# A change to a kernel

A Trainium2 kernel in raw Bass. Each change is traced through the code before it is run; then its result is given, and at the end why.

## The inputs

From the reference program:

~~~python
D_MODEL = 1024
BATCH = 1
SEQ = 512
DEPTH = 1
DEC_BATCH = 8
DEC_SEQ = 1
PAST_LEN = 4096
PAGE_SIZE = 128
MLA_HEADS = 8
MLA_NOPE = 64
MLA_ROPE = 32
MLA_V = 64
KV_RANK = 128
ROPE_THETA = 10000.0
FOX_HEADS = 8
FOX_DIM = 64
D_MIX = MLA_HEADS * MLA_V + FOX_HEADS * FOX_DIM
Q_BLOCK = 128
SPLITS = (MLA_HEADS * MLA_NOPE, MLA_HEADS * MLA_ROPE, KV_RANK, MLA_ROPE,
          FOX_HEADS * FOX_DIM, FOX_HEADS * FOX_DIM, FOX_HEADS * FOX_DIM, FOX_HEADS)
D_IN_PROJ = MLA_HEADS * (MLA_NOPE + MLA_ROPE) + KV_RANK + MLA_ROPE + 3 * FOX_HEADS * FOX_DIM + FOX_HEADS
PEER_HEADS = 8
PEER_KEYS = 128
PEER_EXPERTS = PEER_KEYS * PEER_KEYS
PEER_DKEY = 256
PEER_TOPK = 16
PEER_BLOCK = 128
NORM_EPS = 1e-6
NEG_INF = -1e30
kernel_name = 'hybrid_mla_fox_peer_step'
~~~

## The kernel

This version passes the check below. Parts that the changes do not touch are left out, as marked.

~~~python
from contextlib import ExitStack
import numpy as np
import concourse.bass as bass
from concourse import mybir
ALU = mybir.AluOpType
ACT = mybir.ActivationFunctionType
AX = mybir.AxisListType
F32 = mybir.dt.float32
U32 = mybir.dt.uint32
I32 = mybir.dt.int32
P = 128
D = 1024
DC = D // P
T = 512
NB = T // P
BD = 8
PAST = 4096
PAGE = 128
NPG = PAST // PAGE
H = 8
NOPE = 64
RP = 32
VD = 64
R = 128
# ... lines 25 to 28 left out
WIN = 2472
PHEADS = 8
NHP = 2 * PHEADS
# ... lines 32 to 34 left out
S_MLA = float(KM) ** -0.5
# ... lines 36 to 41 stand in the diff
GS = 456
C_ID, C_MASK, C_TRI, C_ONES, C_COS, C_SIN, C_DIM, C_IOTA, C_END = 0, 128, 256, 384, 512, 592, 672, 706, 722
E_HM, E_BT, E_B, E_VE, E_PAR, E_MOD, E_END = 0, 256, 384, 392, 1416, 1418, 1420
def build(nc, x_prompt, x_sample, w_in, w_k, w_v, w_kT, w_o, w_q, sub_keys, gains, g_cols, g_ffn, consts, dec_consts,
          pages, page_rows, kt_pool, kpe_pool, vn_pool, logf_pool, peer_u, peer_v,
          y_prompt, y_sample, lat_p, kpe_p, fk_p, fv_p, lf_p, lat_s, kpe_s, fk_s, fv_s, lf_s):
    ctx = ExitStack()
    with ctx:
        def sb(name, shape, dt=F32):
            return ctx.enter_context(nc.sbuf_tensor(name, shape, dt))
        def sem(name):
            return ctx.enter_context(nc.semaphore(name))
# ... lines 54 to 63 left out
        win = part(0, DC * WIN).rearrange("p (c n) -> p c n", c=DC)
# ... lines 65 to 75 left out
        xnT = part(172, D).rearrange("p (c t) -> p c t", c=DC)
        wk = part(176, 512)
        wv = part(178, 512)
# ... lines 79 to 81 left out
        wq = part(0, DC * 2048).rearrange("p (c n) -> p c n", c=DC)
        wo = part(64, DC * D).rearrange("p (c n) -> p c n", c=DC)
        qpT = part(128, NHP * P).rearrange("p (g t) -> p g t", g=NHP)
        skT = part(136, NHP * P).rearrange("p (g k) -> p g k", g=NHP)
        sc = part(160, 3 * NHP * P).rearrange("p (i g k) -> p i g k", i=3, g=NHP)
# ... lines 87 to 96 left out
        dcon = part(77, E_END)
# ... lines 98 to 106 left out
        wo_s = part(16, DC * D).rearrange("p (c n) -> p c n", c=DC)
        WQ_S = [160, 168, 176, 0, 8, 48, 56, 144]
# ... lines 109 to 114 stand in the diff
        xTs = part(91, 64).rearrange("p (c t) -> p c t", c=DC)
        qTs = part(91.25, 128).rearrange("p (g t) -> p g t", g=NHP)
        wvs = part(68, 512)
        xs2 = part(64, D)[0:BD, :]
# ... lines 119 to 123 left out
        lgf = dsm[:, 320:352]
# ... lines 125 to 130 stand in the diff
        gf = sb("gf", [P, D])
        con = sb("con", [P, C_END])
        gs = sb("gs", [P, GS])
        gT = sb("gT", [P, 2 * DC])
        ssa = sb("ssa", [P, 4])
        ssv = sb("ssv", [P, 34])
# ... lines 137 to 147 left out
        idxT = sb("idxT", [P, P], U32)
# ... lines 149 to 152 left out
        topi = sb("topi", [P, NHP, TOPK], U32)
        topf = sb("topf", [P, NHP, TOPK])
        mrep = sb("mrep", [P, 256])
        oneh = mrep
        cand = topi[:, :, :].rearrange("p a b -> p (a b)").bitcast(F32)
        bpos = sb("bpos", [P, 3, TOPK], U32)
# ... lines 159 to 168 stand in the diff
        x_in = sem("x_in")
# ... lines 170 to 173 left out
        rows_out = sem("rows_out")
        s_rows = sem("s_rows")
# ... lines 176 to 178 left out
        xn_done = sem("xn_done")
        tr_ps = sem("tr_ps")
        xnT_done = sem("xnT_done")
        proj_ps = sem("proj_ps")
        sq_done = sem("sq_done")
        ckv_done = sem("ckv_done")
        ckv_ps = sem("ckv_ps")
        ckvT_done = sem("ckvT_done")
        kv_ps = sem("kv_ps")
        v_done = sem("v_done")
        xnT2_done = sem("xnT2_done")
        fz_done = sem("fz_done")
        fexp_done = sem("fexp_done")
        lf_done = sem("lf_done")
        c_ps = sem("c_ps")
        rp_done = sem("rp_done")
        rp_copied = sem("rp_copied")
        qk_done = sem("qk_done")
        qk_ps = sem("qk_ps")
# ... lines 198 to 204 left out
        o_ps = sem("o_ps")
        mx_done = sem("mx_done")
        mixT_done = sem("mixT_done")
        op_ps = sem("op_ps")
        xn2_done = sem("xn2_done")
        q_ps = sem("q_ps")
        q_done = sem("q_done")
        sc_ps = sem("sc_ps")
        sc_done = sem("sc_done")
        gexp_in = sem("gexp_in")
        gexp_out = sem("gexp_out")
        top_done = sem("top_done")
        idx_ps = sem("idx_ps")
        idxT_done = sem("idxT_done")
        g = [sem(f"gathered{i}") for i in range(RING)]
        u_used = sem("u_used")
        v_used = sem("v_used")
# ... lines 222 to 228 left out
        s_mT = sem("s_mT")
        s_h = sem("s_h")
        s_gT = sem("s_gT")
        ssk_in = sem("ssk_in")
        gates_done = sem("gates_done")
        oL_done = sem("oL_done")
        oLT_ps = sem("oLT_ps")
# ... lines 236 to 247 left out
        d_ps = sem("d_ps")
# ... lines 249 to 251 left out
        s_sum = sem("s_sum")
        s_op = sem("s_op")
        s_xn = sem("s_xn")
# ... lines 255 to 260 stand in the diff
        s_xb = sem("s_xb")
# ... lines 262 to 265 left out
        swo_in = sem("swo_in")
        swq_in = sem("swq_in")
# ... lines 268 to 275 left out
        pd_done = sem("pd_done")
# ... lines 277 to 282 stand in the diff
        def _(sp):
# ... lines 284 to 308 stand in the diff
                sp.dma_start(outs[2].rearrange("t (h d) -> t h d", h=H), kf[:, :, 0:FD]).then_inc(rows_out, 16)
                sp.dma_start(outs[3], V[0:n, vb, 512:1024]).then_inc(rows_out, 16)
                sp.dma_start(outs[4], lf[0:n, b, :]).then_inc(rows_out, 16)
                if b == SBLK:
                    sp.dma_start(qs_dram, Qk[0:n, :]).then_inc(s_rows, 16)
# ... lines 314 to 343 stand in the diff
                                       max_val=kt_pool.shape[0] - 1)
# ... lines 345 to 358 left out
            sp.dma_start(sqd[0:BD, 0, :], vs_dram).then_inc(v_in, 16)
# ... lines 360 to 380 stand in the diff
        @block.gpsimd
        def _(pool):
            def gather(table, index, q):
                pool.indirect_dma_start(ring[:, q % RING, :], None, table,
                                        bass.IndirectOffsetOnAxis(ap=index, axis=0)).then_inc(g[q % RING], 16)
            pool.wait_ge(rows_out, 80 * (NB + 1))
            pool.wait_ge(s_rows, 64)
            for b in range(NB):
                pool.wait_ge(top_done, b + 1)
                if b == 2:
                    pool.wait_ge(lg_in, 1)
                    for i in range(NPG):
                        pool.indirect_dma_start(LG[:, i * P:(i + 1) * P], None, logf_pool,
# ... lines 394 to 403 stand in the diff
                    if k >= RING:
                        pool.wait_ge(v_used, P * b + k - RING + 1)
                    else:
                        pool.wait_ge(u_used, P * (b + 1) + k - RING + 1)
                    gather(peer_v, idxT[:, gcol(k):gcol(k) + 1], 2 * P * b + P + k)
# ... lines 409 to 418 stand in the diff
            def step(ins):
                steps[0] += 1
                ins.then_inc(a_step, 1)
                act.wait_ge(a_step, steps[0])
            def rms(n, k):
                steps[1] += 1
# ... lines 425 to 460 stand in the diff
                nc.scalar.activation(k3[:, :, NOPE:KM], rp9[0:n, 8:9, :].to_broadcast([n, H, RP]),
# ... lines 462 to 468 stand in the diff
                    src = ps[0:kd, QKB[gi], :].rearrange("p (h t) -> p h t", h=4)
                    h0 = 4 * (gi % 4)
                    dst = QT[0:kd, h0:h0 + 4, :] if gi < 4 else KT[0:kd, h0:h0 + 4, b * P:(b + 1) * P]
                    nc.scalar.activation(dst, src, ACT.Copy).then_inc(qk_even, 1)
                w = (b + 1) * P
                def copy_pT(hh):
                    act.wait_ge(pT_ps, 16 * b + hh + 1)
                    if 16 * b + hh >= 2:
                        act.wait_ge(o_ps, 16 * b + hh - 1)
                    nc.scalar.activation(PT[:, hh % 2, 0:w], ps[:, 4 + hh % 2, 0:w],
                                         ACT.Copy).then_inc(pT_done[1], 1)
# ... lines 480 to 500 left out
            for b in range(NB):
                act.wait_ge(h_made, b + 1)
                nc.scalar.activation(xn2[:, b, :], hb[:, :], ACT.Square, accum_out=ssa[:, 3:4]).then_inc(sumsq, 1)
                rms(P, 1)
                act.wait_ge(tr_ps, NB + 1 + NB + b + 1)
                act.wait_ge(h_stored, 16 * (b + 1))
                for i in range(2):
                    last = nc.scalar.activation(hb[:, i * 512:(i + 1) * 512], ps[:, 6 + i, :], ACT.Copy)
# ... lines 509 to 528 stand in the diff
            nc.scalar.activation(qpT8[0:RP], ps[0:RP, 6, 64:128].rearrange("p (c b) -> p c b", c=8),
                                 ACT.Copy).then_inc(d_sb, 1)
            act.sem_inc(sqd_done, 2)
            act.sem_inc(abr_done, 2)
            def gelu(b):
                act.wait_ge(u_used, P * (b + 1))
                nc.scalar.activation(acc[:, :], acc[:, :], ACT.Gelu).then_inc(gelu_done, 1)
            def load_h(b):
# ... lines 537 to 543 stand in the diff
                act.dma_start(y_prompt[b * P:(b + 1) * P, :], hb[:, :]).then_inc(stored, 16)
# ... lines 545 to 594 left out
            act.wait_ge(oLT_ps, 1)
            nc.scalar.activation(oLT, ps[:, 7, 0:P], ACT.Copy).then_inc(s_sum, 1)
            act.wait_ge(dm_done, 1)
            step(nc.scalar.activation(oX[0:BD, 0:512], mxs[0:BD, 0:512], ACT.Square, accum_out=ssa[0:BD, 1:2]))
            nc.scalar.activation(oX[0:BD, 0:512], mxs[0:BD, 512:1024], ACT.Square,
# ... lines 600 to 602 left out
            nc.scalar.activation(mxs[0:BD, :], hs[0:BD, :], ACT.Square, accum_out=ssa[0:BD, 3:4]).then_inc(sumsq, 1)
            rms(BD, 1)
# ... lines 605 to 611 stand in the diff
            nc.scalar.activation(acc[:, 0:BD], acc[:, 0:BD], ACT.Gelu).then_inc(gelu_done, 1)
# ... lines 613 to 615 left out
        def _(dve):
            count = {"step": 0, "rms": 0, "ssq": 0, "sq": 0}
            V_ = nc.vector
            def step(ins):
                count["step"] += 1
                ins.then_inc(v_step, 1)
                dve.wait_ge(v_step, count["step"])
# ... lines 623 to 629 left out
            def rms_of(n, src, dim):
                count["ssq"] += 1
                dve.wait_ge(sumsq, count["ssq"])
# ... lines 633 to 636 left out
            def bc(ap, n, h, d):
# ... lines 638 to 653 stand in the diff
                                            gT[:, 4 * i:4 * i + 4].unsqueeze(2).to_broadcast([P, 4, n]), ALU.mult)
                last.then_inc(xnT_done, 1)
                count["sq"] += 1
                dve.wait_ge(sq_done, count["sq"])
# ... lines 658 to 665 left out
                step(V_.tensor_tensor(fz[0:n, 0, :], ps[0:n, 4, TAIL_F:TAIL], gs[0:n, G_BF:G_BF + H], ALU.add))
# ... lines 667 to 674 stand in the diff
                V_.tensor_scalar(rv[0:n, 8:16], rv[0:n, 8:16], S_FOX, None, ALU.mult)
# ... lines 676 to 693 left out
                step(V_.tensor_tensor(rp9[0:n, :, 0:16], rt[0:n, 0], rt[0:n, 1], ALU.subtract))
# ... lines 695 to 701 stand in the diff
                dve.wait_ge(sq_done, count["sq"])
                step(V_.tensor_reduce(ssv[0:n, 0:8], heads(sq[0:n, 0:512], n), AX.X, ALU.add))
                V_.tensor_scalar(ssv[0:n, 0:8], ssv[0:n, 0:8], 1.0 / NOPE, EPS, ALU.mult, ALU.add).then_inc(rms_in, 1)
                rms(n, 8)
# ... lines 706 to 719 stand in the diff
                    kd = KM if gi % 4 < 2 else KF
# ... lines 721 to 725 left out
                def copy_pT(hh):
                    dve.wait_ge(pT_ps, 16 * b + hh + 1)
                    if 16 * b + hh >= 2:
                        dve.wait_ge(o_ps, 16 * b + hh - 1)
# ... lines 730 to 738 left out
                dve.wait_ge(o_ps, 16 * (b + 1))
                step(V_.reciprocal(rs[:, :], rs[:, :]))
                V_.tensor_tensor(heads(mx[:, 0:512], P), heads(ps[:, 0, :], P), bc(rs[:, 0:8], P, H, VD), ALU.mult)
                V_.tensor_tensor(heads(mx[:, 512:1024], P), heads(ps[:, 1, :], P), bc(rs[:, 8:16], P, H, VD),
                                 ALU.mult).then_inc(mx_done, 1)
# ... lines 744 to 756 stand in the diff
                for i in range(2):
                    last = V_.tensor_tensor(hb[:, i * 512:(i + 1) * 512], ps[:, i, :],
                                            hb[:, i * 512:(i + 1) * 512], ALU.add)
# ... lines 760 to 769 left out
            def top_subkeys(b, scores, lo, hi):
                n = ROWS[b]
                for hp in range(lo, hi):
                    top16(topv[0:n, hp, :], topi[0:n, hp, :], scores(hp), n, P)
            def top_experts(b):
# ... lines 775 to 796 left out
                V_.tensor_copy(eidx[0:n, :], eidf[0:n, :]).then_inc(top_done, 1)
# ... lines 798 to 805 left out
            def scores_of(b):
                return lambda hp: sc[:, b % 3, hp, :]
# ... lines 808 to 814 stand in the diff
# ... lines 815 to 861 left out
            def u_phase(b, between):
                for k in range(SLOTS):
# ... lines 864 to 868 left out
                    V_.tensor_tensor_reduce(ring[:, q % RING, :], ring[:, q % RING, :], xn2[:, b, :], 1.0, 0.0,
                                            ALU.mult, ALU.add, acc[:, k:k + 1]).then_inc(u_used, 1)
# ... lines 871 to 873 left out
                if b:
                    dve.wait_ge(v_used, P * b)
                V_.tensor_copy(Wd, ps[:, 7, 0:P].rearrange("p (j c) -> p j c", j=4)).then_inc(W_done, 1)
            def add_y(b):
                dve.wait_ge(v_used, P * (b + 1))
                dve.wait_ge(h_in, 16 * (b + 1))
                for i in range(2):
                    last = V_.tensor_tensor(hb[:, i * 512:(i + 1) * 512], ps[:, i, :],
# ... lines 882 to 894 stand in the diff
                        15: [decode_queries_2]})
            top_subkeys(1, scores_of(1), 0, 16)
            top_experts(1)
            u_phase(1, {1: [lambda: add_y(0)], 2: [lambda: copy_idxT(1)]})
            top_subkeys(2, scores_of(2), 0, 16)
# ... lines 900 to 982 left out
# ... lines 983 to 1021 stand in the diff
                    for j in range(4):
                        h = 4 * (gi % 2) + j
                        o = (H * KM if fox else 0) + h * kd
                        last = T_.transpose(ps[0:kd, QKB[gi], j * P:(j + 1) * P], src[:, o:o + kd], ident)
                    last.then_inc(qk_ps, 1)
# ... lines 1027 to 1043 left out
                def values(hh):
# ... lines 1045 to 1049 left out
                    last.then_inc(o_ps, 1)
                scores(0)
                for hh in range(16):
                    if hh + 1 < 16:
                        scores(hh + 1)
                    turn(hh)
# ... lines 1056 to 1067 stand in the diff
                                         start=(c == 0), stop=(c == DC - 1))
                last.then_inc(op_ps, 1)
            def route(b):
                pe.wait_ge(xn2_done, b + 1)
                transposes(xn2[:, b, :], (6, 7), P)
                pe.wait_ge(xnT2_done, b + 1)
# ... lines 1074 to 1097 stand in the diff
            def turn_w(b):
# ... lines 1099 to 1111 stand in the diff
                                         ring[:, q % RING, 512 * i:512 * i + 512], start=(c == 0), stop=(c == 31),
                                         tile_position=(0, 32 * j), skip_group_check=True)
                    last.then_inc(v_used, 1)
# ... lines 1115 to 1121 left out
            last.then_inc(d_ps, 1)
# ... lines 1123 to 1197 left out
            with pe.Fori(0, NPG // 2) as it:
                for s in range(2):
# ... lines 1200 to 1205 left out
                    for par in range(2):
                        pe.wait_ge(k_in[par], pe.snap(it * 128 + (128 * NPG + 64 * s + 64)))
                        pe.sem_inc(p_step, 1)
                        for j in range(4):
                            T_.matmul(ps[32 * j:32 * j + 32, 4 + par, :], pTd[:, s, 32 * j:32 * j + 32],
                                      kbuf[:, par, j, 0:512], start=False, stop=True,
                                      tile_position=(0, 32 * j), skip_group_check=True)
                        for j in range(4):
                            last = T_.matmul(ps[32 * j:32 * j + 32, 6, par * P:(par + 1) * P],
                                             pTd[:, s, 32 * j:32 * j + 32], kbuf[:, par, j, 512:640],
                                             start=False, stop=True, tile_position=(0, 32 * j),
# ... lines 1217 to 1259 stand in the diff
            pe.wait_ge(selT_done, 1)
# ... lines 1261 to 1307 left out
    for row in range(P):
# ... lines 1309 to 1322 left out
    win = np.concatenate([cols[0], cols[4], cols[5], cols[6], cols[1], cols[2], cols[3], cols[7]], axis=1)
    ukv = w_ukv[0].reshape(R, H, NOPE + VD)
    w_k = np.ascontiguousarray(ukv[:, :, :NOPE]).reshape(R, H * NOPE)
    w_v = np.ascontiguousarray(ukv[:, :, NOPE:]).reshape(R, H * VD)
# ... lines 1327 to 1331 left out
    pages = page_table.reshape(4, 2, NPG).transpose(2, 1, 0).reshape(1, -1)
# ... lines 1333 to 1361 left out
~~~

## The check

Each version is built for the chip and then run in the instruction-level simulator with its race detector on. The run must end, and the outputs must be finite and agree with the reference within bounds. A version can fail by a data race, a semaphore race, a deadlock, NaN or inf, wrong values, a read of memory that it has not written, or a refusal by the build. The simulator fills memory that was never written with NaN and refuses most reads of bytes that still belong to an earlier tile.

## Change 1, to the kernel above

~~~diff
--- before.py
+++ after.py
@@ -36,6 +36,7 @@
 S_FOX = float(FD) ** -0.5
 NEG = -1e30
 RING = 8
+U_AHEAD = [8, 3, 3, 2]
 TAIL_QPE, TAIL_CKV, TAIL_KPE, TAIL_F = 0, 256, 384, 416
 TAIL = 424
 G_QN, G_QPE, G_CKV, G_KPE, G_KN, G_FQ, G_FK, G_BF = 0, 64, 96, 224, 256, 320, 384, 448
@@ -109,6 +110,7 @@
         wq_s = [part(k, 2048) for k in WQ_S]
         skT_s = part(152, 2048).rearrange("p (g k) -> p g k", g=NHP)
         oX = part(83, 512)
+        qrow = oX
         oL = part(85, 128)
         oLT = part(85.5, 128)
         mxs = part(87, D)
@@ -125,6 +127,7 @@
         lgi = dsm[:, 352:384].bitcast(U32)
         prow = dsm[:, 384:416].bitcast(I32)
         Wd = W32[:, :, :, :].rearrange("p j c m -> p j (c m)")[:, :, 0:1024:33]
+        SCB = [6, 7, 0, 1]
         QKB = [7, 0, 1, 2, 3, 4, 5, 6]
         hs = part(72, D)
         hb = sb("hb", [P, D])
@@ -159,10 +162,12 @@
         bposf = sb("bposf", [P, 2, TOPK])
         isel = sb("isel", [P, 2, TOPK])
         ptab = sb("ptab", [1, BD * NPG], I32)
+        idxS = sb("idxS", [P, BD], U32)
         ps = ctx.enter_context(nc.psum_tensor("ps", [P, 8, 512], F32))
         ident = con[:, C_ID:C_ID + P]
         const_in = sem("const_in")
-        win_in = sem("win_in")
+        const2_in = sem("const2_in")
+        win_in = [sem(f"win_in{c}") for c in range(DC)]
         wq_in = sem("wq_in")
         wo_in = sem("wo_in")
         sk_in = sem("sk_in")
@@ -255,6 +260,8 @@
         s_tr = sem("s_tr")
         s_xT = sem("s_xT")
         s_q = sem("s_q")
+        s_qr = sem("s_qr")
+        s_qt = sem("s_qt")
         s_qT = sem("s_qT")
         s_sc = sem("s_sc")
         s_u = sem("s_u")
@@ -277,6 +284,7 @@
         block = ctx.enter_context(nc.Block())
         ROWS = [P] * NB + [BD]
         SBLK = NB
+        ORDER = [SBLK] + list(range(NB))
         def gcol(i):
             return 32 * (i % 4) + i // 4
         @block.sync
@@ -284,25 +292,24 @@
             sp.dma_start(con[:, :], consts).then_inc(const_in, 16)
             sp.dma_start(gs[:, :], gains.partition_broadcast(P)).then_inc(const_in, 16)
             sp.dma_start(gT[:, :], g_cols).then_inc(const_in, 16)
-            sp.dma_start(hb[:, :], x_prompt[0:P, :]).then_inc(x_in, 16)
+            sp.dma_start(hb[0:BD, :], x_sample).then_inc(x_in, 16)
             for c in range(DC):
-                sp.dma_start(win[:, c, :], w_in[:, c, :]).then_inc(win_in, 16)
-            sp.dma_start(wk, w_k).then_inc(const_in, 16)
-            sp.dma_start(wv, w_v).then_inc(const_in, 16)
-            sp.dma_start(gf[:, :], g_ffn.partition_broadcast(P)).then_inc(const_in, 16)
-            sp.dma_start(ptab[:, :], pages).then_inc(const_in, 16)
-            for b in range(NB + 1):
+                sp.dma_start(win[:, c, :], w_in[:, c, :]).then_inc(win_in[c], 16)
+            sp.dma_start(wk, w_k).then_inc(const2_in, 16)
+            sp.dma_start(wv, w_v).then_inc(const2_in, 16)
+            sp.dma_start(gf[:, :], g_ffn.partition_broadcast(P)).then_inc(const2_in, 16)
+            sp.dma_start(ptab[:, :], pages).then_inc(const2_in, 16)
+            for t, b in enumerate(ORDER):
                 n = ROWS[b]
-                if b + 1 <= NB:
-                    sp.wait_ge(xn_done, 2 * b + 1)
-                    nx = x_prompt[(b + 1) * P:(b + 2) * P, :] if b + 1 < NB else x_sample
-                    sp.dma_start(hb[0:ROWS[b + 1], :], nx).then_inc(x_in, 16)
+                if t < NB:
+                    sp.wait_ge(xn_done, 2 * t if t else 1)
+                    sp.dma_start(hb[:, :], x_prompt[t * P:(t + 1) * P, :]).then_inc(x_in, 16)
                 outs = ([lat_p[b * P:(b + 1) * P], kpe_p[b * P:(b + 1) * P], fk_p[b * P:(b + 1) * P],
                          fv_p[b * P:(b + 1) * P], lf_p[b * P:(b + 1) * P]] if b < NB
                         else [lat_s, kpe_s, fk_s, fv_s, lf_s])
                 vb = b if b < NB else 0
-                sp.wait_ge(qk_done, b + 1)
-                sp.wait_ge(v_done, 2 * (b + 1))
+                sp.wait_ge(qk_done, t + 1)
+                sp.wait_ge(v_done, 2 * (t + 1))
                 sp.dma_start(outs[0], ckvn[0:n, :]).then_inc(rows_out, 16)
                 sp.dma_start(outs[1], rp9[0:n, 8, :]).then_inc(rows_out, 16)
                 kf = Kk[0:n, H * KM:].rearrange("p (h d) -> p h d", h=H)
@@ -314,30 +321,32 @@
                     sp.dma_start(ks_dram, Kk[0:n, :]).then_inc(s_rows, 16)
                     sp.dma_start(vs_dram, V[0:n, 0, 512:1024]).then_inc(s_rows, 16)
                     sp.dma_start(cs_dram, ckvn[0:n, :]).then_inc(s_rows, 16)
-            sp.wait_ge(mixT_done, NB)
+                if b == NB - 1:
+                    for c in range(DC):
+                        sp.dma_start(wq[:, c, :], w_q[:, c, :]).then_inc(wq_in, 16)
+                    for c in range(3):
+                        sp.dma_start(wo[:, c, :], w_o[:, c, :]).then_inc(wo_in, 16)
+            sp.dma_start(hb[:, :], x_prompt[0:P, :]).then_inc(x_in, 16)
             sp.wait_ge(rows_out, 80 * (NB + 1))
-            sp.wait_ge(s_rows, 64)
-            for c in range(DC):
+            sp.wait_ge(qk_ps, 8 * NB)
+            sp.dma_start(skT, sub_keys).then_inc(sk_in, 16)
+            sp.wait_ge(o_ps, 16 * NB)
+            for c in range(3, DC):
                 sp.dma_start(wo[:, c, :], w_o[:, c, :]).then_inc(wo_in, 16)
-            for c in range(DC):
-                sp.dma_start(wq[:, c, :], w_q[:, c, :]).then_inc(wq_in, 16)
-            sp.dma_start(skT, sub_keys).then_inc(sk_in, 16)
             for b in range(NB):
                 if b:
-                    sp.wait_ge(q_ps, b)
-                else:
-                    sp.wait_ge(xn_done, 2 * NB + 1)
-                sp.dma_start(hb[:, :], x_prompt[b * P:(b + 1) * P, :]).then_inc(x_in, 16)
+                    sp.wait_ge(q_ps, 4 * b)
+                    sp.dma_start(hb[:, :], x_prompt[b * P:(b + 1) * P, :]).then_inc(x_in, 16)
                 sp.wait_ge(h_made, b + 1)
                 sp.dma_start(h_dram[b * P:(b + 1) * P, :], hb[:, :]).then_inc(h_stored, 16)
-            sp.wait_ge(sc_done, NB)
+            sp.wait_ge(sc_done, 4 * NB)
             sp.dma_start(dcon, dec_consts).then_inc(dec_in, 16)
             sp.dma_start(wkd, w_k).then_inc(dec_in, 16)
             sp.dma_start(wkTd, w_kT).then_inc(dec_in, 16)
             sp.dma_start(SB[0:BD, 0:QW], qs_dram).then_inc(dec_in, 16)
             sp.dma_start(SA[0:BD, 0:QW], ks_dram).then_inc(dec_in, 16)
             sp.dma_start(prow, page_rows).then_inc(dec_in, 16)
-            sp.wait_ge(const_in, 16 * 7)
+            sp.wait_ge(const2_in, 16 * 4)
             def load_unit(i, par, keys):
                 for j in range(4):
                     pg = sp.value_load(ptab[0:1, bass.ds(i * 8 + (par * 4 + j), 1)], min_val=0,
@@ -360,21 +369,22 @@
             sp.dma_start(sqd[0:BD, 1, 0:R], cs_dram).then_inc(v_in, 16)
             sp.dma_start(wvs, w_v).then_inc(v_in, 16)
             sp.wait_ge(soft_exp, 1)
+            sp.wait_ge(top_done, NB)
+            for c in range(DC):
+                sp.dma_start(wo_s[:, c, :], w_o[:, c, :]).then_inc(swo_in, 16)
+            for c in (0, 1, 2, 7):
+                sp.dma_start(wq_s[c], w_q[:, c, :]).then_inc(swq_in, 16)
             with sp.Fori(0, NPG) as i:
                 for par in range(2):
                     sp.wait_ge(k_used, sp.snap(2 * i + (2 * NPG + par - 1)))
                     sp.sem_inc(l_step, 1)
                     load_unit(i, par, False)
-            for c in range(DC):
-                sp.dma_start(wo_s[:, c, :], w_o[:, c, :]).then_inc(swo_in, 16)
-            sp.wait_ge(u_used, P * NB)
-            for c in (0, 1, 2, 7):
-                sp.dma_start(wq_s[c], w_q[:, c, :]).then_inc(swq_in, 16)
-            sp.dma_start(skT_s, sub_keys).then_inc(ssk_in, 16)
             sp.wait_ge(k_used, 4 * NPG)
             sp.dma_start(hs[0:BD, :], x_sample).then_inc(sx_in, 16)
             for c in (3, 4, 5, 6):
                 sp.dma_start(wq_s[c], w_q[:, c, :]).then_inc(swq_in, 16)
+            sp.wait_ge(u_used, P * NB)
+            sp.dma_start(skT_s, sub_keys).then_inc(ssk_in, 16)
             sp.wait_ge(rows_out, 80 * (NB + 1))
             sp.wait_ge(h_stored, 16 * NB)
             sp.wait_ge(stored, 16 * (NB + 1))
@@ -394,10 +404,10 @@
                                                 bass.IndirectOffsetOnAxis(ap=lgi[:, i:i + 1], axis=0)
                                                 ).then_inc(lg_gathered, 16)
                 for k in range(SLOTS):
-                    if k >= RING:
-                        pool.wait_ge(u_used, P * b + k - RING + 1)
-                    elif b:
-                        pool.wait_ge(v_used, P * b + k - RING + 1)
+                    if b:
+                        pool.wait_ge(v_used, P * b + min(k - RING + 1, 0))
+                    if k >= U_AHEAD[b]:
+                        pool.wait_ge(u_used, P * b + k - U_AHEAD[b] + 1)
                     gather(peer_u, eidx[:, k:k + 1], 2 * P * b + k)
                 pool.wait_ge(idxT_done, b + 1)
                 for k in range(P):
@@ -409,10 +419,10 @@
             pool.wait_ge(idxT_done, NB + 1)
             for k in range(BD):
                 pool.wait_ge(v_used, P * NB + k - RING + 1)
-                gather(peer_u, idxT[:, k:k + 1], 2 * P * NB + k)
+                gather(peer_u, idxS[:, k:k + 1], 2 * P * NB + k)
             for k in range(BD):
                 pool.wait_ge(s_u, k + 1)
-                gather(peer_v, idxT[:, k:k + 1], 2 * P * NB + BD + k)
+                gather(peer_v, idxS[:, k:k + 1], 2 * P * NB + BD + k)
         @block.scalar
         def _(act):
             steps = [0, 0, 0]
@@ -425,36 +435,36 @@
                 act.wait_ge(rms_in, steps[1])
                 step(nc.scalar.activation(lnv[0:n, 0:k], ssv[0:n, 0:k], ACT.Ln))
                 nc.scalar.activation(r0v[0:n, 0:k], lnv[0:n, 0:k], ACT.Exp, scale=-0.5).then_inc(rms_out, 1)
-            act.wait_ge(const_in, 16 * 7)
-            for b in range(NB + 1):
+            for t, b in enumerate(ORDER):
                 n = ROWS[b]
                 vb = b if b < NB else 0
-                act.wait_ge(x_in, 16 * (b + 1))
-                if 0 < b:
-                    act.wait_ge(mixT_done, b)
+                act.wait_ge(x_in, 16 * (t + 1))
+                if t > 1:
+                    act.wait_ge(mixT_done, t - 1)
                 nc.scalar.activation(sq[0:n, 0:D], hb[0:n, :], ACT.Square,
                                      accum_out=ssa[0:n, 0:1]).then_inc(sumsq, 1)
                 rms(n, 1)
                 for i, m in ((0, 512), (1, 512), (2, 512), (4, 416)):
-                    act.wait_ge(proj_ps, 5 * b + i + 1)
+                    act.wait_ge(proj_ps, 5 * t + i + 1)
                     if i == 0:
                         act.wait_ge(rms_out, steps[1])
                     o = min(i, 3) * 512
                     last = nc.scalar.activation(sq[0:n, o:o + m], ps[0:n, i, 0:m], ACT.Square)
                 last.then_inc(sq_done, 1)
-                if b == SBLK:
-                    act.wait_ge(rows_out, 80 * b)
+                if b == 0:
+                    act.wait_ge(rows_out, 80)
+                    act.wait_ge(s_rows, 64)
                 nc.scalar.activation(V[0:n, vb, 512:1024], ps[0:n, 3, :], ACT.Copy).then_inc(v_done, 1)
                 rms(n, 34)
-                act.wait_ge(fz_done, b + 1)
+                act.wait_ge(fz_done, t + 1)
                 step(nc.scalar.activation(fz[0:n, 2, :], fz[0:n, 1, :], ACT.Exp, scale=-1.0))
                 nc.scalar.activation(fz[0:n, 3, :], fz[0:n, 2, :], ACT.Ln, bias=1.0).then_inc(fexp_done, 1)
-                act.wait_ge(ckv_ps, b + 1)
+                act.wait_ge(ckv_ps, t + 1)
                 nc.scalar.activation(ckvT[:, 0:n], ps[:, 7, 0:n], ACT.Copy).then_inc(ckvT_done, 1)
-                act.wait_ge(kv_ps, b + 1)
+                act.wait_ge(kv_ps, t + 1)
                 nc.scalar.activation(sq[0:n, 0:512], ps[0:n, 5, :], ACT.Square).then_inc(sq_done, 1)
                 nc.scalar.activation(V[0:n, vb, 0:512], ps[0:n, 6, :], ACT.Copy).then_inc(v_done, 1)
-                act.wait_ge(rp_done, b + 1)
+                act.wait_ge(rp_done, t + 1)
                 q3 = Qk[0:n, 0:H * KM].rearrange("p (h d) -> p h d", h=H)
                 k3 = Kk[0:n, 0:H * KM].rearrange("p (h d) -> p h d", h=H)
                 nc.scalar.activation(q3[:, :, NOPE:KM], rp9[0:n, 0:8, :], ACT.Copy)
@@ -462,7 +472,7 @@
                                      ACT.Copy).then_inc(rp_copied, 1)
                 rms(n, 8)
                 if b == SBLK:
-                    break
+                    continue
                 for gi in range(0, 8, 2):
                     act.wait_ge(qk_ps, 8 * b + gi + 1)
                     kd = KM if gi % 4 < 2 else KF
@@ -509,20 +519,23 @@
                 last.then_inc(xnT2_done, 1)
                 if b == 1:
                     gate_exp(0)
-                act.wait_ge(q_ps, b + 1)
-                if b:
-                    act.wait_ge(sc_ps, b)
-                for i in range(4):
-                    last = nc.scalar.activation(qpT[:, 4 * i:4 * i + 4, :], ps[:, 2 + i, :]
-                                                .rearrange("p (g t) -> p g t", g=4), ACT.Copy)
-                last.then_inc(q_done, 1)
-                act.wait_ge(sc_ps, b + 1)
-                if b == 3:
-                    act.wait_ge(top_done, 1)
-                for i, bank in enumerate((6, 7, 0, 1)):
-                    last = nc.scalar.activation(sc[:, b % 3, 4 * i:4 * i + 4, :], ps[:, bank, :]
-                                                .rearrange("p (g t) -> p g t", g=4), ACT.Copy)
-                last.then_inc(sc_done, 1)
+                def copy_queries(i):
+                    act.wait_ge(q_ps, 4 * b + i + 1)
+                    if b:
+                        act.wait_ge(sc_ps, 4 * b - 3 + i)
+                    nc.scalar.activation(qpT[:, 4 * i:4 * i + 4, :], ps[:, 2 + i, :]
+                                         .rearrange("p (g t) -> p g t", g=4), ACT.Copy).then_inc(q_done, 1)
+                def copy_scores(i):
+                    act.wait_ge(sc_ps, 4 * b + i + 1)
+                    if b == 3 and i == 0:
+                        act.wait_ge(top_done, 1)
+                    nc.scalar.activation(sc[:, b % 3, 4 * i:4 * i + 4, :], ps[:, SCB[i], :]
+                                         .rearrange("p (g t) -> p g t", g=4), ACT.Copy).then_inc(sc_done, 1)
+                copy_queries(0)
+                for i in range(1, 4):
+                    copy_queries(i)
+                    copy_scores(i - 1)
+                copy_scores(3)
             act.wait_ge(dq_done, 1)
             act.wait_ge(d_ps, 1)
             nc.scalar.activation(qTd, ps[:, 6, 0:64].rearrange("p (c b) -> p c b", c=8), ACT.Copy)
@@ -537,7 +550,7 @@
                 if b:
                     act.wait_ge(stored, 16 * b)
                 else:
-                    act.wait_ge(q_ps, NB)
+                    act.wait_ge(q_ps, 4 * NB)
                 act.dma_start(hb[:, :], h_dram[b * P:(b + 1) * P, :]).then_inc(h_in, 16)
             def store_y(b):
                 act.wait_ge(y_done, b + 1)
@@ -605,7 +618,11 @@
             act.wait_ge(s_tr, 2)
             nc.scalar.activation(xTs, ps[:, 7, 0:64].rearrange("p (c t) -> p c t", c=DC), ACT.Copy).then_inc(s_xT, 1)
             act.wait_ge(s_q, 1)
-            nc.scalar.activation(qTs, ps[:, 6, 0:128].rearrange("p (c t) -> p c t", c=NHP), ACT.Copy).then_inc(s_qT, 1)
+            for j in range(4):
+                last = nc.scalar.activation(qrow[32 * j:32 * j + BD, :], ps[32 * j:32 * j + BD, 6, :], ACT.Copy)
+            last.then_inc(s_qr, 1)
+            act.wait_ge(s_qt, 1)
+            nc.scalar.activation(qTs, ps[:, 7, 0:128].rearrange("p (c t) -> p c t", c=NHP), ACT.Copy).then_inc(s_qT, 1)
             gate_exp(4)
             store_y(3)
             act.wait_ge(s_u, BD)
@@ -638,16 +655,16 @@
                 return ap.unsqueeze(2).to_broadcast([n, h, d])
             def gb(a, n, h, d):
                 return gs[0:n, a:a + d].unsqueeze(1).to_broadcast([n, h, d])
-            dve.wait_ge(const_in, 16 * 7)
+            dve.wait_ge(const_in, 16 * 3)
             q3f = Qk[:, H * KM:].rearrange("p (h d) -> p h d", h=H)
             k3f = Kk[:, H * KM:].rearrange("p (h d) -> p h d", h=H)
             V_.memset(q3f[:, :, FD:FD + 1], 1.0)
             step(V_.memset(k3f[:, :, FD + 1:FD + 2], 1.0))
-            for b in range(NB + 1):
+            for t, b in enumerate(ORDER):
                 n = ROWS[b]
                 rms_of(n, ssa[0:n, 0:1], D)
                 V_.tensor_scalar(mx[0:n, :], hb[0:n, :], rv[0:n, 0:1], None, ALU.mult).then_inc(xn_done, 1)
-                dve.wait_ge(tr_ps, (b + 1) + min(b, NB))
+                dve.wait_ge(tr_ps, 2 * t if t else 1)
                 for i in range(2):
                     last = V_.tensor_tensor(xnT[:, 4 * i:4 * i + 4, 0:n],
                                             ps[:, 5 + i, 0:4 * n].rearrange("p (c t) -> p c t", c=4),
@@ -667,8 +684,10 @@
                 V_.scalar_tensor_tensor(fz[0:n, 1, :], fz[0:n, 0, :], -1.0, fz[0:n, 0, :], ALU.mult,
                                         ALU.max).then_inc(fz_done, 1)
                 rms(n, 34)
-                if b:
-                    dve.wait_ge(rows_out, 80 * b)
+                if t:
+                    dve.wait_ge(rows_out, 80 * t)
+                if t == 1:
+                    dve.wait_ge(s_rows, 64)
                 V_.scalar_tensor_tensor(ckvn[0:n, :], ps[0:n, 4, TAIL_CKV:TAIL_KPE], rv[0:n, 32:33],
                                         gs[0:n, G_CKV:G_CKV + R], ALU.mult, ALU.mult).then_inc(ckv_done, 1)
                 V_.tensor_scalar(rv[0:n, 0:8], rv[0:n, 0:8], S_MLA, None, ALU.mult)
@@ -695,7 +714,7 @@
                 V_.tensor_tensor(rt[0:n, 0], x1, sin, ALU.mult)
                 step(V_.tensor_tensor(rt[0:n, 1], x2, cos, ALU.mult))
                 V_.tensor_tensor(rp9[0:n, :, 16:32], rt[0:n, 0], rt[0:n, 1], ALU.add).then_inc(rp_done, 1)
-                dve.wait_ge(fexp_done, b + 1)
+                dve.wait_ge(fexp_done, t + 1)
                 V_.scalar_tensor_tensor(lf[0:n, b, :], fz[0:n, 0, :], 0.0, fz[0:n, 3, :], ALU.min,
                                         ALU.subtract).then_inc(lf_done, 1)
                 count["sq"] += 1
@@ -706,14 +725,14 @@
                 step(V_.tensor_tensor(k3[:, :, 0:NOPE], heads(ps[0:n, 5, :], n), bc(rv[0:n, 0:8], n, H, NOPE), ALU.mult))
                 step(V_.tensor_tensor(k3[:, :, 0:NOPE], k3[:, :, 0:NOPE], gb(G_KN, n, H, NOPE), ALU.mult))
                 if b == SBLK:
-                    dve.wait_ge(rp_copied, b + 1)
+                    dve.wait_ge(rp_copied, t + 1)
                     V_.memset(q3f[0:n, :, FD + 1:FD + 2], 0.0)
                     V_.memset(k3f[0:n, :, FD:FD + 1], 0.0).then_inc(qk_done, 1)
-                    break
+                    continue
                 dve.wait_ge(c_ps, b + 1)
                 cc = ps[:, 7, 256:256 + H].unsqueeze(2)
                 V_.tensor_copy(q3f[:, :, FD + 1:FD + 2], cc)
-                dve.wait_ge(rp_copied, b + 1)
+                dve.wait_ge(rp_copied, t + 1)
                 V_.tensor_scalar(k3f[:, :, FD:FD + 1], cc, -1.0, None, ALU.mult).then_inc(qk_done, 1)
                 for gi in range(1, 8, 2):
                     dve.wait_ge(qk_ps, 8 * b + gi + 1)
@@ -744,13 +763,14 @@
                 rms_of(P, ssa[:, 1:3], 512)
                 V_.tensor_scalar(mx[:, 0:512], mx[:, 0:512], rv[:, 0:1], None, ALU.mult)
                 V_.tensor_scalar(mx[:, 512:1024], mx[:, 512:1024], rv[:, 1:2], None, ALU.mult).then_inc(xn_done, 1)
-                dve.wait_ge(tr_ps, 2 * (b + 1))
+                dve.wait_ge(tr_ps, 2 * t + 1)
                 for i in range(2):
                     last = V_.tensor_tensor(mixT[:, b, 4 * i:4 * i + 4, :],
                                             ps[:, 6 + i, :].rearrange("p (c t) -> p c t", c=4),
                                             gT[:, DC + 4 * i:DC + 4 * i + 4].unsqueeze(2).to_broadcast([P, 4, P]),
                                             ALU.mult)
                 last.then_inc(mixT_done, 1)
+            dve.wait_ge(const2_in, 16 * 4)
             def norm2(b):
                 dve.wait_ge(op_ps, b + 1)
                 dve.wait_ge(x_in, 16 * (NB + 1 + b + 1))
@@ -808,7 +828,7 @@
             def copy_idxT(b):
                 n = ROWS[b]
                 dve.wait_ge(idx_ps, b + 1)
-                V_.tensor_copy(idxT[:, 0:n], ps[:, 7, 0:n]).then_inc(idxT_done, 1)
+                V_.tensor_copy((idxT if b < NB else idxS)[:, 0:n], ps[:, 7, 0:n]).then_inc(idxT_done, 1)
             def decode_queries_1():
                 dve.wait_ge(dec_in, 96)
                 sc1 = SR[0:BD, 0:16 * KM]
@@ -882,13 +902,13 @@
                                             hb[:, i * 512:(i + 1) * 512], ALU.add)
                 last.then_inc(y_done, 1)
             def zero_W():
-                dve.wait_ge(sc_ps, NB)
+                dve.wait_ge(sc_ps, 4 * NB)
                 step(V_.memset(W32[:, :, :, :].rearrange("p j c m -> p (j c m)"), 0.0))
             norm2(0)
-            dve.wait_ge(sc_done, 1)
-            top_subkeys(0, scores_of(0), 0, 8)
+            for i in range(4):
+                dve.wait_ge(sc_done, i + 1)
+                top_subkeys(0, scores_of(0), 4 * i, 4 * i + 4)
             norm2(1)
-            top_subkeys(0, scores_of(0), 8, 16)
             top_experts(0)
             norm2(2)
             u_phase(0, {4: [lambda: norm2(3)], 11: [lambda: copy_idxT(0), zero_W], 13: [decode_queries_1],
@@ -983,39 +1003,47 @@
         @block.tensor
         def _(pe):
             T_ = nc.tensor
-            pe.wait_ge(const_in, 16 * 7)
+            pe.wait_ge(const_in, 16 * 3)
             def transposes(src, banks, n):
                 for c in range(DC):
                     last = T_.transpose(ps[:, banks[c // 4], (c % 4) * n:(c % 4) * n + n],
                                         src[0:n, c * P:(c + 1) * P], ident[0:n, 0:n])
                 last.then_inc(tr_ps, 1)
-            for b in range(NB + 1):
+            for t, b in enumerate(ORDER):
                 n = ROWS[b]
-                pe.wait_ge(xn_done, b + 1 + min(b, NB))
+                pe.wait_ge(xn_done, 2 * t if t else 1)
                 transposes(mx, (5, 6), n)
-                pe.wait_ge(xnT_done, b + 1)
-                for i in range(5):
+                pe.wait_ge(xnT_done, t + 1)
+                def project_in(i, c):
                     w = 512 if i < 4 else TAIL
+                    ins = T_.matmul(ps[0:n, i, 0:w], xnT[:, c, 0:n], win[:, c, 512 * i:512 * i + w],
+                                    start=(c == 0), stop=(c == DC - 1))
+                    if c == DC - 1:
+                        ins.then_inc(proj_ps, 1)
+                if t == 0:
                     for c in range(DC):
-                        if b == 0 and i == 0:
-                            pe.wait_ge(win_in, 16 * DC)
-                        last = T_.matmul(ps[0:n, i, 0:w], xnT[:, c, 0:n], win[:, c, 512 * i:512 * i + w],
-                                         start=(c == 0), stop=(c == DC - 1))
-                    last.then_inc(proj_ps, 1)
-                pe.wait_ge(ckv_done, b + 1)
+                        pe.wait_ge(win_in[c], 16)
+                        for i in range(5):
+                            project_in(i, c)
+                    pe.wait_ge(const2_in, 16 * 4)
+                else:
+                    for i in range(5):
+                        for c in range(DC):
+                            project_in(i, c)
+                pe.wait_ge(ckv_done, t + 1)
                 T_.transpose(ps[:, 7, 0:n], ckvn[0:n, :], ident[0:n, 0:n]).then_inc(ckv_ps, 1)
-                pe.wait_ge(ckvT_done, b + 1)
+                pe.wait_ge(ckvT_done, t + 1)
                 T_.matmul(ps[0:n, 5, :], ckvT[:, 0:n], wk, start=True, stop=True)
                 T_.matmul(ps[0:n, 6, :], ckvT[:, 0:n], wv, start=True, stop=True).then_inc(kv_ps, 1)
                 if b == SBLK:
-                    break
-                pe.wait_ge(lf_done, b + 1)
+                    continue
+                pe.wait_ge(lf_done, t + 1)
                 for a in range(b + 1):
                     lhs = con[:, C_TRI:C_TRI + P] if a == b else con[:, C_ONES:C_ONES + P]
                     last = T_.matmul(ps[:, 7, 256:256 + H], lhs, lf[:, a, :], start=(a == 0), stop=(a == b))
                 last.then_inc(c_ps, 1)
-                pe.wait_ge(qk_done, b + 1)
-                pe.wait_ge(v_done, 2 * (b + 1))
+                pe.wait_ge(qk_done, t + 1)
+                pe.wait_ge(v_done, 2 * (t + 1))
                 for gi in range(8):
                     kd, fox = (KM, 0) if gi % 4 < 2 else (KF, 1)
                     src = Qk if gi < 4 else Kk
@@ -1056,12 +1084,12 @@
                     if hh:
                         values(hh - 1)
                 values(15)
-                pe.wait_ge(xn_done, 2 * (b + 1))
+                pe.wait_ge(xn_done, 2 * t + 1)
                 transposes(mx, (6, 7), P)
             pe.wait_ge(wo_in, 16 * DC)
             def project(b):
                 if b:
-                    pe.wait_ge(sc_done, b)
+                    pe.wait_ge(sc_done, 4 * b)
                 for i in range(2):
                     for c in range(DC):
                         last = T_.matmul(ps[:, i, :], mixT[:, b, c, :], wo[:, c, 512 * i:512 * i + 512],
@@ -1074,24 +1102,31 @@
                 if b == 0:
                     pe.wait_ge(wq_in, 16 * DC)
                     pe.wait_ge(sk_in, 16)
-                for hp in range(NHP):
-                    for c in range(DC):
-                        last = T_.matmul(ps[:, 2 + hp // 4, P * (hp % 4):P * (hp % 4) + P],
-                                         wq[:, c, P * hp:P * hp + P], hb[:, c * P:(c + 1) * P],
-                                         start=(c == 0), stop=(c == DC - 1))
-                last.then_inc(q_ps, 1)
-                pe.wait_ge(q_done, b + 1)
-                for hp in range(NHP):
-                    last = T_.matmul(ps[:, (6, 7, 0, 1)[hp // 4], P * (hp % 4):P * (hp % 4) + P], qpT[:, hp, :],
-                                     skT[:, hp, :], start=True, stop=True)
-                last.then_inc(sc_ps, 1)
+                def queries(i):
+                    for hp in range(4 * i, 4 * i + 4):
+                        for c in range(DC):
+                            last = T_.matmul(ps[:, 2 + i, P * (hp % 4):P * (hp % 4) + P],
+                                             wq[:, c, P * hp:P * hp + P], hb[:, c * P:(c + 1) * P],
+                                             start=(c == 0), stop=(c == DC - 1))
+                    last.then_inc(q_ps, 1)
+                def subkey_scores(i):
+                    pe.wait_ge(q_done, 4 * b + i + 1)
+                    for hp in range(4 * i, 4 * i + 4):
+                        last = T_.matmul(ps[:, SCB[i], P * (hp % 4):P * (hp % 4) + P], qpT[:, hp, :],
+                                         skT[:, hp, :], start=True, stop=True)
+                    last.then_inc(sc_ps, 1)
+                queries(0)
+                for i in range(1, 4):
+                    queries(i)
+                    subkey_scores(i - 1)
+                subkey_scores(3)
             for b in range(NB):
                 project(b)
                 route(b)
             def turn_idx(b):
                 n = ROWS[b]
                 pe.wait_ge(top_done, b + 1)
-                pe.wait_ge(sc_done, NB)
+                pe.wait_ge(sc_done, 4 * NB)
                 if b:
                     pe.wait_ge(W_done, b)
                 T_.transpose(ps[:, 7, 0:n], eidf[0:n, :], ident[0:n, 0:n]).then_inc(idx_ps, 1)
@@ -1099,13 +1134,15 @@
                 pe.wait_ge(w_done, b + 1)
                 pe.wait_ge(idxT_done, b + 1)
                 T_.transpose(ps[:, 7, 0:P], acc[:, :], ident).then_inc(w_ps, 1)
-            def v_phase(b):
+            def v_phase(b, between={}):
                 pe.wait_ge(W_done, b + 1)
                 if b:
                     pe.wait_ge(y_done, b)
                 for k in range(P):
                     q = 2 * P * b + P + k
                     c, j = k // 4, k % 4
+                    if k in between:
+                        between[k]()
                     pe.wait_ge(g[q % RING], 16 * (q // RING + 1))
                     for i in range(2):
                         last = T_.matmul(ps[32 * j:32 * j + 32, i, :], W32[:, j, c, :],
@@ -1217,43 +1254,57 @@
                                              skip_group_check=True)
                         last.then_inc(k_used, 1)
             turn_w(3)
-            v_phase(3)
-            pe.wait_ge(oL_done, 1)
-            T_.transpose(ps[:, 7, 0:P], oL, ident).then_inc(oLT_ps, 1)
-            pe.wait_ge(s_sum, 1)
-            T_.matmul(ps[0:BD, 2, :], dcon[:, E_B:E_B + BD], oX, start=True, stop=True)
-            for h in range(H):
-                last = T_.matmul(ps[0:BD, 3, VD * h:VD * h + VD], oLT[:, 8 + h::16], wvs[:, VD * h:VD * h + VD],
-                                 start=True, stop=True)
-            last.then_inc(d_ps, 1)
-            pe.wait_ge(s_xn, 1)
-            for c in range(DC):
-                last = T_.transpose(ps[:, 7, 8 * c:8 * c + 8], mxs[0:BD, c * P:(c + 1) * P], ident[0:BD, 0:BD])
-            last.then_inc(s_tr, 1)
-            pe.wait_ge(s_mT, 1)
-            pe.wait_ge(swo_in, 16 * DC)
-            for i in range(2):
+            def turn_latents():
+                pe.wait_ge(oL_done, 1)
+                T_.transpose(ps[:, 7, 0:P], oL, ident).then_inc(oLT_ps, 1)
+            def heads_by_token():
+                pe.wait_ge(s_sum, 1)
+                T_.matmul(ps[0:BD, 2, :], dcon[:, E_B:E_B + BD], oX, start=True, stop=True)
+                for h in range(H):
+                    last = T_.matmul(ps[0:BD, 3, VD * h:VD * h + VD], oLT[:, 8 + h::16], wvs[:, VD * h:VD * h + VD],
+                                     start=True, stop=True)
+                last.then_inc(d_ps, 1)
+            def turn_s(rows, count):
+                pe.wait_ge(s_xn, count)
                 for c in range(DC):
-                    last = T_.matmul(ps[0:BD, 2 + i, :], xTs[:, c, :], wo_s[:, c, 512 * i:512 * i + 512],
-                                     start=(c == 0), stop=(c == DC - 1))
-            last.then_inc(s_op, 1)
-            pe.wait_ge(s_xn, 2)
-            for c in range(DC):
-                last = T_.transpose(ps[:, 7, 8 * c:8 * c + 8], xs2[:, c * P:(c + 1) * P], ident[0:BD, 0:BD])
-            last.then_inc(s_tr, 1)
-            pe.wait_ge(s_xT, 1)
-            pe.wait_ge(swq_in, 16 * DC)
-            for hp in range(NHP):
-                for c in range(DC):
-                    last = T_.matmul(ps[:, 6, 8 * hp:8 * hp + 8], wq_s[c][:, P * hp:P * hp + P], xTs[:, c, :],
-                                     start=(c == 0), stop=(c == DC - 1))
-            last.then_inc(s_q, 1)
-            pe.wait_ge(s_qT, 1)
-            pe.wait_ge(ssk_in, 16)
-            for hp in range(NHP):
-                last = T_.matmul(ps[0:BD, 2 + hp // 4, P * (hp % 4):P * (hp % 4) + P], qTs[:, hp, :],
-                                 skT_s[:, hp, :], start=True, stop=True)
-            last.then_inc(s_sc, 1)
+                    last = T_.transpose(ps[:, 7, 8 * c:8 * c + 8], rows[:, c * P:(c + 1) * P], ident[0:BD, 0:BD])
+                last.then_inc(s_tr, 1)
+            def project_s():
+                pe.wait_ge(s_mT, 1)
+                pe.wait_ge(swo_in, 16 * DC)
+                for i in range(2):
+                    for c in range(DC):
+                        last = T_.matmul(ps[0:BD, 2 + i, :], xTs[:, c, :], wo_s[:, c, 512 * i:512 * i + 512],
+                                         start=(c == 0), stop=(c == DC - 1))
+                last.then_inc(s_op, 1)
+            def queries_s(lo, hi):
+                if lo == 0:
+                    pe.wait_ge(s_xT, 1)
+                    pe.wait_ge(swq_in, 16 * DC)
+                for c in range(lo, hi):
+                    for j in range(4):
+                        last = T_.matmul(ps[32 * j:32 * j + BD, 6, :], xTs[:, c, :], wq_s[c][:, 512 * j:512 * j + 512],
+                                         start=(c == 0), stop=(c == DC - 1), tile_position=(0, 32 * j),
+                                         skip_group_check=True)
+                if hi == DC:
+                    last.then_inc(s_q, 1)
+            def turn_queries_s():
+                pe.wait_ge(s_qr, 1)
+                for hp in range(NHP):
+                    j = hp // 4
+                    last = T_.transpose(ps[:, 7, 8 * hp:8 * hp + 8], qrow[32 * j:32 * j + BD, P * (hp % 4):P * (hp % 4) + P],
+                                        ident[32 * j:32 * j + BD, 32 * j:32 * j + BD])
+                last.then_inc(s_qt, 1)
+            def scores_s():
+                pe.wait_ge(s_qT, 1)
+                pe.wait_ge(ssk_in, 16)
+                for hp in range(NHP):
+                    last = T_.matmul(ps[0:BD, 2 + hp // 4, P * (hp % 4):P * (hp % 4) + P], qTs[:, hp, :],
+                                     skT_s[:, hp, :], start=True, stop=True)
+                last.then_inc(s_sc, 1)
+            v_phase(3, {4: turn_latents, 8: heads_by_token, 16: lambda: turn_s(mxs[0:BD, :], 1), 22: project_s,
+                        32: lambda: turn_s(xs2, 2), 40: lambda: queries_s(0, 4), 42: lambda: queries_s(4, 8),
+                        48: turn_queries_s, 54: scores_s})
             pe.wait_ge(gates_done, NB + 1)
             T_.transpose(ps[:, 7, 8:16], gate[0:BD, 0, :], ident[0:BD, 0:BD])
             turn_idx(SBLK)
~~~

### Trace

1. The diff, in order.
- Constants: `U_AHEAD = [8, 3, 3, 2]`, `SCB`, and `qrow = oX` (part 83, 512 columns).
- New `idxS` [P, 8] U32. `const2_in`, eight `win_in[c]`, `s_qr` and `s_qt` are added. `ORDER = [4,0,1,2,3]`.
- SP: sample rows load first. `wq` and three `wo` chunks load after block 3's rows, `skT` after `qk_ps`, the rest of `wo` after `o_ps`. Decode weights `wo_s` and `wq_s[0,1,2,7]` load before the value loop, and `skT_s` last.
- Pool: u gathers take a new throttle, and the sample uses `idxS`.
- ACT: loop by `t`, query and score copies per bank, `qrow` copies.
- DVE: loop by `t`, `copy_idxT` into `idxS`, split top_subkeys.
- PE: loop by `t`, chunk-major projection at t=0, routing interleaved, sample work inside `v_phase(3)`, four column tiles into bank 6.

2. Counts of `xn_done`. t=0 (sample) gives 1. Each prompt block gives two: t=1 gives 2 and 3, t=2 gives 4 and 5, t=4 gives 8 and 9. PE waits `2 * t if t else 1`: 1, 2, 4, 6, 8, and then `2 * t + 1`: 3, 5, 7, 9. Both match. `tr_ps` runs the same way and ends at 9; later ACT waits `NB + 1 + NB + b + 1` = 10 for b=0, also matching. SP loads `hb` for t+1 after `2t`: at t=0 value 1, at t=1 value 2. The increment sits on the DVE op that reads `hb`. Does ACT's Square read of `hb` end first? `rms_of` waits `sumsq`, which that Square increments, so the reload is ordered.

3. `x_in`. The sample load makes 16 and loads at t=0..3 reach 80. The post-loop load makes 96, which `16 * (NB + 1 + b + 1)` expects at b=0. That load follows SP's t=4 waits on `qk_done` 5, later than the t=4 read of `hb`. Loads in flight: load t+1 is issued after `xn_done` 2t, itself after ACT waited for load t, so counts cannot mix.

4. `mixT_done`. ACT waits `t - 1` for t>1; t=2 needs block 0 done. At t=1 nothing is needed from attention, but `sq` of t=0 was read by DVE. The Square at t=1 overwrites `sq[0:D]`, while DVE reduces `sq[0:n, 0:512]` at t=0 after `sq_done` 2. The t=0 ACT tail is `rms(n, 8)`, which waits `rms_in`, set after that reduce by `step`. So the read is closed.

5. Row outputs. DVE before writing `ckvn` waits `rows_out` 80t, and at t=1 also `s_rows` 64. ACT before `V[.., 512:1024]` at b=0 waits both. `V[0:n, 0, 0:512]` comes later. `Qk` and `Kk` at t=1 are written by DVE after those waits; ACT writes them after `rp_done`, which DVE raises later still. The `q3f` 1.0 column: the sample sets `q3f[0:8, FD+1]` to 0 and `k3f[0:8, FD]` to 0. Prompt blocks write those same columns again from `cc`. The constant columns `q3f FD` and `k3f FD+1` stay 1.0. Is the memset at t=0 read by the DMA before rewriting? `s_rows` closes it. `lf[0:n, b, :]` is indexed by block, so it is disjoint.

6. PSUM across t=0 to t=1. PE at t=1 transposes into banks 5 and 6 after `xn_done` 2. Readers at t=0: DVE reads bank 5 for `k3`, in program order before its t=1 work. ACT copies bank 6 to `V` before `rp_copied`, and the DVE t=1 norm needs `sumsq` from a later ACT instruction. ACT completion is covered by the wait of `rms`'s step after it on a strict FIFO engine. Banks 0 to 4 at t=1 follow `xnT_done` 2, after the DVE reads. ACT bank 3 (`V`) likewise precedes.

7. Chunk-major projection at t=0. Banks 0 to 4 each accumulate one open group; `start` at c=0 clears only its own bank. `proj_ps` increments five times at c=7, in bank order. Each `win_in[c]` reaches 16 from one DMA. `wk` and `wv` are covered by `const2_in` 64 before use. `gf` and `ptab` are also under it; DVE waits before `norm2`. `const_in` is now 48 from three loads, and DVE and PE wait for it. ACT dropped its const wait: does ACT read constants first? Its printed instructions before `rms_out` read `hb` and tiles made by DVE or ACT, and its `rms_in` waits follow DVE, which waited.

8. `wq` at part 0 overlays `win` (0 to ~77 KiB) and `wo` at 64 KiB spans to 96. Loads at b=3 are issued after `qk_done` 5, and `ckv_done` follows `proj_ps`, so `win` has been read by PE. `wq` spans 0 to 64 KiB. `wo` chunks 0 to 2 cover 64 to 76 KiB, inside `win`'s 79104 bytes (77.25 KiB). `wo` chunk 3 starts at 76 and waits for `o_ps` 64. `skT` at 136 to 144 waits `qk_ps` 32, suggesting `Qk`/`Kk` there, plus `rows_out` 400, which covers the output rows read from `Kk`. `rows_out` 400 includes all five blocks; the `s_rows` wait was removed, but DVE's t=1 wait precedes `qk_done`, so it is implied. The regions between 77 and 144 are in omitted lines.

9. Routing at b. PE: queries 0, queries 1, scores 0 into bank 6, and so on. Banks 6 and 7 held the `xn2` transposes; ACT copied both before `xnT2_done`, which PE waited for. Banks 0 and 1 held the output projection, read by `norm2` before `xn2_done`. Query banks 2..5 for b+1 are rewritten after `project(b+1)` waits `sc_done` 4(b+1), by which time ACT copied all. ACT overwrites `qpT` group i after `sc_ps` 4b-3+i: for b=1, i=0, value 1, group 0 of block 0. Correct. The b==3 score copy into slot 0 waits `top_done` 1, on i==0. A cycle is possible? DVE order: subkeys 0, norm2(1), top_experts(0), norm2(2), u_phase(0) with norm2(3) inside it. `top_done` 1 comes before norm2(3), so there is no cycle. SP's `q_ps` 4b guards the `hb` reload.

10. u gathers. For b=0, `U_AHEAD` 8: k≥8 waits `u_used` k-7. For b=1: `v_used` 128+min(k-7,0), k=0 gives 121, and k≥3 waits `u_used` 128+k-2. Slot q = 256+k reuses the slot of q-8, a v gather of block 0, used when `v_used` ≥ 121+k; for k≥7, 128. At k≥8 the slot needs `u_used` 128+k-7, and the stricter wait covers it. Is there a deadlock with `u_used` at k=3? DVE consumes u k=0 once gathered; `add_y(0)` inside u_phase(1) waits `v_used` 128, fed by PE from already-issued v gathers. V gathers: `if k >= RING` waits `v_used`, else `u_used` 128(b+1)+k-7. Unchanged. At b=3, U_AHEAD 2 waits k-1, fine.

11. `eidx` and `idxT`: the sample index goes to `idxS`, written by DVE under `idxT_done` 5, which Pool waits before the gather. `idxT` is no longer overwritten by the sample index. Yet `turn_idx(SBLK)` stays after v_phase(3), as does its `top_done` wait.

12. Decode weights. `wo_s` at 16 to 48 and `wq_s` 0,1,2,7 at 160,168,176,144 now load after `top_done` 4. `sc` is at 160 to 184, and `top_experts(3)` follows its last reading of `sc`. But is DVE's `top_done` 4 reached without SP's value loop? The DVE order is subkeys 3 and experts 3 somewhere in omitted lines 900 to 982. SP now waits `top_done` 4 before any value loads; if DVE does decode value work before top_experts(3), a cycle forms. The printed PE order puts its value loop before `turn_w(3)`, and `turn_idx(3)` in omitted lines. PE's `k_in` waits in the value loop now need DVE's experts(3), through that SP wait. The DVE order is not printed, so it cannot be decided. The first key load in the preamble was issued at line 345 to 358 (also omitted).

13. Are the regions 16 to 48, 144 and 160 to 184 free during the value loop? `wo_s` formerly loaded after the whole loop had issued, with all but the last `k_used` met. The value loop uses `kbuf`, `SA` and `pTd`, whose parts are left out. `wq_s[7]` at 144 to 152 and `skT_s` at 152 to 160 formerly waited `u_used` 512; now only `skT_s` does. `skT_s`'s narrow guard suggests region 152 to 160 is read by the u phase, while 144, 160, 168 and 176 are scores' or earlier space. xn2 is [P,4,1024], 16 KiB; if it sat at 144 to 160 the moved `wq_s[7]` would overlap it at 144 to 152. `xn2[:, 3, :]` occupies only the last 4 KiB, 156 to 160 in that case, and blocks 0 to 2 have finished their u phases before `top_done` 4 if experts(3) follow u_phase(2), as experts(1) follows u_phase(0). That fits the split: 144 to 152 free, 152 to 160 guarded.

14. Four column tiles in bank 6. Each `start=(c==0)` clears only its quadrant, since M=8 from partition 32j. Group interleaving is in different quadrants. The Trainium skill (PSUM) confirms quadrants are independent. Legality: output starts at 32j, `tile_position=(0, 32 * j)`. Same row tile, so no row-tile collision. Shape 8 x 512 is one bank. `ps` partitions 8..31 are not copied. The ACT copies read `32j:32j+8`, and `qrow` gets the same rows.

15. `turn_queries_s`: transpose input at partitions 32j to 32j+8, K=8, `ident[32j:32j+8, 32j:32j+8]` is an 8x8 identity on the same partitions, output [128, 8] at bank 7 from partition 0. The row tile is 32j, inferred from the operands. Different row tiles write bank 7 within one run of transposes: hp 0..3 from row 0, 4..7 from row 32. The Trainium skill (PSUM) warns that two TensorE writes from different row tiles into one bank × quadrant collide, and software must synchronise. No wait stands between hp=3 and hp=4 here. Does the check detect it? Whether the race detector treats same-engine PE writes with different row tiles as a conflict is not stated; the four outputs are at disjoint columns, and measured silicon behaviour raises the error at four or more columns. The check runs in the simulator, so the numbers would still be right there.

16. Insertion in `v_phase(3)`. V uses banks 0, 1; sample work uses 2 to 7. Interleaved matmuls in other banks do not disturb its groups. Bank 7 at k=4: W was copied before `W_done` 4, which v_phase awaits. Deadlock: `turn_latents` needs `oL_done` from DVE; the DVE sample work must not wait for `v_used` 512. If DVE calls `add_y(3)` before the sample norm, PE would hang. ACT's printed order is sample work, `gate_exp(4)`, then `store_y(3)`, so `add_y(3)` is apparently late already. Pool's v gathers for block 3 wait for `u_used` at k below 8 and from k=8 for `v_used`, which this PE loop itself raises. Bank 6 at k=40: its earlier decode latents were read before `oL_done`. Scores 2..5 at k=54: banks 2, 3 were read by `s_xn` work; banks 4, 5 by earlier reads before `oL`.

17. `qrow = oX` (83 to 85): PE reads `oX` in `heads_by_token`, ACT rewrites it as Square junk after `dm_done`, then the `qrow` copies follow `s_q`. The order comes from `step` on the first Square and, for the second, from `sumsq`, which DVE waits for before it raises the `rms_in` that ACT waits for. `xs2` at 64 to 68, `wvs` 68, `hs` 72 do not overlap.

18. Weighing. The semaphore arithmetic, reuse of `hb`, `sc`, `qpT` and index tiles all close. The remaining exposure is the mixed row tiles of step 15 and the omitted layout and DVE order of steps 12, 13 and 16. The riskiest access with a closing line is the early `wq_s` load over `sc`, closed by `sp.wait_ge(top_done, NB)`. The forecast leans to a pass, with a race over the row-tile writes or overlaid regions as the main alternative.

Verdict before the run: it passes the check (chance of passing: 66 in 100).

### Result

The version failed with a data race.

~~~text
PsumBankConflict: PSUM bank conflict (core 0): PE WRITE(ps) and the earlier PE WRITE(ps) both use PSUM bank 7, partitions 0-31, and nothing orders them: the earlier instruction is PE instruction #5817 and engine PE is only synchronized with PE instructions through #5801. PSUM collision: two Tensor Engine matmuls from different row tiles (stationary operands at SBUF partitions 0 and 32, tiling mode 32x128) write the same PSUM bank quadrant (partitions 0-127 and 0-127) without ordering. The PE array runs different row tiles of one tiling mode concurrently; on trn2 this is NRT error 1004 (PSUM_COLLISION) at 4 or more fp32 columns per matmul and silently wrong sums at 1-2 columns.
Prior Instruction I-14502 :  PE Matmult out=[dt.float32@ps_set+3608:[[4096, 128], [1, 8]]] in=[dt.float32@con_set:[[722, 8], [1, 8]], dt.float32@arena_set+21632:[[47104, 8], [1, 128]]] start_tensor_calc=True stop_tensor_calc=True is_transpose=True tile_size=(32, 128) tile_position=(0, 0) 
Current Instruction I-14503 :  PE Matmult out=[dt.float32@ps_set+3616:[[4096, 128], [1, 8]]] in=[dt.float32@con_set+23136:[[722, 8], [1, 8]], dt.float32@arena_set+1528576:[[47104, 8], [1, 128]]] start_tensor_calc=True stop_tensor_calc=True is_transpose=True tile_size=(32, 128) tile_position=(32, 0) 
~~~

## Trying a fix

Step 15 found it: the two bank 7 writes, at SBUF partitions 0 and 32, are hp=3 and hp=4 of turn_queries_s. PE #5817 is synchronized only through #5801. Each j gets its own bank; banks 2 to 5 are next written only after s_qT.

~~~diff
--- before.py
+++ after.py
@@ -623,5 +623,8 @@
             last.then_inc(s_qr, 1)
             act.wait_ge(s_qt, 1)
-            nc.scalar.activation(qTs, ps[:, 7, 0:128].rearrange("p (c t) -> p c t", c=NHP), ACT.Copy).then_inc(s_qT, 1)
+            for j in range(4):
+                last = nc.scalar.activation(qTs[:, 4 * j:4 * j + 4, :],
+                                            ps[:, 2 + j, 0:32].rearrange("p (c t) -> p c t", c=4), ACT.Copy)
+            last.then_inc(s_qT, 1)
             gate_exp(4)
             store_y(3)
@@ -1293,5 +1296,6 @@
                 for hp in range(NHP):
                     j = hp // 4
-                    last = T_.transpose(ps[:, 7, 8 * hp:8 * hp + 8], qrow[32 * j:32 * j + BD, P * (hp % 4):P * (hp % 4) + P],
+                    last = T_.transpose(ps[:, 2 + j, 8 * (hp % 4):8 * (hp % 4) + 8],
+                                        qrow[32 * j:32 * j + BD, P * (hp % 4):P * (hp % 4) + P],
                                         ident[32 * j:32 * j + BD, 32 * j:32 * j + BD])
                 last.then_inc(s_qt, 1)
~~~

Each bank from 2 to 5 now receives four transposes of one row tile, 32 columns in all, and four copies fill the same 16 groups of qTs. The semaphore counts stay. The output projection in banks 2 and 3 was likely read before s_xn reached 2, and the decode sums in banks 4 and 5 likely before oL_done. The main risk is a second fault in the sample tail, which the stopped run never reached. Chance of passing: 84 in 100.

The patched version passed the check.

A bank per row tile adds no order between the transposes, but it removes the shared bank, and the pass bears out that this is enough. It costs three more ACT copies and gives up none of the change. The try misread one number: #5817 is the earlier write itself, and it is engine PE that is synchronized only through #5801, so that write is not covered. That banks 2 to 5 had been read by then was guessed from left-out lines and agrees with the pass; the patched version was not run on a chip.

## Why change 1 failed

The deciding rule stands in the message and in the Trainium skill (PSUM): different row tiles may not write one bank × quadrant at once, and disjoint columns do not help. The skill measured error 1004 at four or more fp32 columns, and eight are written here, so a chip is exposed too (this kernel not run there). Before the change, the query matmuls wrote the transposed queries directly with K=128, in one row tile. The same change of row tile recurs at hp=8 and hp=12.

The trace in hindsight. Step 15 reached the exact pair: "No wait stands between hp=3 and hp=4 here." It then discounted it with "The check runs in the simulator, so the numbers would still be right there", as if only numerical agreement counted. The check also runs a race detector, and the result reports this PSUM bank conflict as a data race. The cited skill rule already said that software must order such writes.

Step 18 repeated the mistake by ranking a fault with no closing line below a pass. The printed lines needed only the operand starts 0 and 32, one tiling mode, one output bank and quadrant, and the absence of a wait or an explicit drain.

The case that step 14 closed is different: its stationary operand `xTs[:, c, :]` spans all partitions, so the four writes share a row tile and go to different quadrants. In the patched version the four row tiles remain, but each has a bank of its own.

To carry over. When a change feeds TensorE from slices that start at different ones of partitions 0, 32, 64 and 96, check that unordered writes from different row tiles of one tiling mode never share a PSUM bank and quadrant, even at disjoint columns. If no line orders them, that is a race, whatever the values would be.
